# A change to a kernel

A Trainium2 kernel in Tile. Each change is traced through the code before it is run; then its result is given, and at the end why.

## The inputs

From the reference program:

~~~python
D_MODEL = 2048
BATCH = 1
SEQ = 256
DEPTH = 1
N_MIXERS = 3
N_HEADS = 16
HEAD_DIM = D_MODEL // N_HEADS
D_FF = 4 * D_MODEL
CONV_WIDTH = 31
MOBA_BLOCK = 256
MOBA_TOPK = 3
MOBA_Q_CHUNK = 16
FOX_Q_BLOCK = 128
NORM_EPS = 1e-6
NEG_INF = -1e30
LAYER_MIXERS = tuple(i % N_MIXERS for i in range(DEPTH))
N_CONV = LAYER_MIXERS.count(0)
N_MOBA = LAYER_MIXERS.count(1)
N_FOX = LAYER_MIXERS.count(2)
HEAD_DIM_2 = 128
N_HEADS_A = D_MODEL // 256
N_KV_A = max(1, N_HEADS_A // 4)
N_HEADS_B = D_MODEL // 256
GRID_W = 64
NA_ROWS = 8
NA_COLS = 16
Q_BLOCK = 128
ROPE_THETA = 10000.0
ROPE_AXIS_DIM = HEAD_DIM_2 // 2
D_FF_2 = -(-(8 * D_MODEL) // (3 * 256)) * 256
IN_SPLITS = (
    N_HEADS_A * HEAD_DIM_2,
    N_KV_A * HEAD_DIM_2,
    N_KV_A * HEAD_DIM_2,
    N_HEADS_B * HEAD_DIM_2,
    N_HEADS_B * HEAD_DIM_2,
    N_HEADS_B * HEAD_DIM_2,
    D_MODEL,
    D_MODEL,
)
D_IN = sum(IN_SPLITS)
_drawn_inputs = setup_inputs
def setup_inputs(seed=0):
    out = dict(first_inputs(seed))
    for name, value in second_inputs(seed + 1).items():
        if name != "x":
            out[name + "_2"] = value
    return out
def setup_inputs(seed=0):
    import zlib
    import numpy as np
    out = dict(_drawn_inputs(seed))
    spreads = {}
    factors = {'norm1_g': 4.596,
     'norm2_g': 3.33,
     'conv_b_in': 4.764,
     'conv_ln_g': 4.229,
     'conv_ln_b': 4.739,
     'conv_b_out': 2.927,
     'b_ada_2': 5.749,
     'norm1_w_2': 8.0,
     'q_norm_w_2': 8.0,
     'k_norm_w_2': 8.0,
     'nat_rpb_2': 51.242,
     'norm2_w_2': 6.909,
     'conv_dw_b': 3.667}
    for name, (base, spread) in spreads.items():
        noise = np.random.default_rng([zlib.crc32(name.encode()), seed]).standard_normal(out[name].shape)
        drawn = base * np.exp(spread * noise) if base else spread * noise
        out[name] = jnp.asarray(drawn.astype(out[name].dtype))
    for name, factor in factors.items():
        out[name] = (out[name] * factor).astype(out[name].dtype)
    return out
~~~

## The kernel

This version passes the check below. Parts that the changes do not touch are left out, as marked.

~~~python
import math
from contextlib import ExitStack, contextmanager
import numpy as np
import concourse.bass as bass
import concourse.tile as tile
from concourse import mybir
F32 = mybir.dt.float32
F32R = mybir.dt.float32r
AF = mybir.ActivationFunctionType
ALU = mybir.AluOpType
AX = mybir.AxisListType
P = 128
D = 2048
KB = D // P
S = 256
HD = 128
GRID_W = 64
NA_ROWS = 8
NA_COLS = 16
CONV_W = 31
D_FF = 8192
D_FF2 = 5632
EPS = 1e-6
SCALE = HD ** -0.5
FF_GROUPS = (16, 14, 14)
AHEAD = 1
CONV_PACE = 1.1
LN_STEPS = 6
WOUT_PACE = 1.2
MLP_PACE = 0.64
MERGE_PACE = 1.5
FFN_PACE = 0.18
QKV_PACE = 0.3
EARLY = 6
SLICES = 8
NATIVE = (8, 11, 14)
PE_CONV = (4, 10, 14, 15)
POOL_CONV = (1, 3, 5, 7, 9, 12)
NPROD = 8
NU = 7
PAD = 4
TAPS = 8
POOL_TAPS = 8
LAG = 2
RING = 6
QKV_ORDER = [8, 9, 10, 11, *range(8)] + [b + i for i in range(8) for b in (12, 20, 28)]
_VEC = [
    ("c", 16), ("c_2", 16), ("norm1_g", 16), ("norm2_g", 16), ("mod_b", 96),
    ("conv_b_in", 32), ("conv_dw_b", 16), ("conv_ln_g", 16), ("conv_ln_b", 16),
    ("conv_b_out", 16), ("norm1_w_2", 16), ("norm2_w_2", 16), ("b_ada_2", 96),
    ("final_w_2", 16), ("q_norm_w_2", 1), ("k_norm_w_2", 1), ("conv_dw_w", 16 * CONV_W),
    ("conv_pe_w", 32 * len(PE_CONV)),
]
VOFF = {}
_o = 0
for _n, _w in _VEC:
    VOFF[_n] = _o
    _o += _w
NVEC = _o
C_ID, C_COS, C_SIN, C_ROT, C_FLIP, C_MASK, C_REP, NCONST = 0, 128, 384, 640, 768, 896, 960, 992
class Builder:
    def __init__(self, ctx, tc, a):
        self.tc, self.nc, self.a = tc, tc.nc, a
        pool = lambda n, b, **k: ctx.enter_context(tc.tile_pool(name=n, bufs=b, **k))
        self.big = pool("big", 1)
        self.wp = pool("wp", 4)
        self.sp = pool("sp", 4)
        self.tp = pool("tp", 8)
        self.ps = pool("ps", 5, space=bass.MemoryType.PSUM)
        self.n = 0
# ... lines 71 to 73 left out
        self.between = None
        self.plan, self.ahead = self.weights(), []
    @contextmanager
    def in_order(self):
        block = self.nc.cur_bb.bb.instructions
        n = len(block)
        yield
        last = {}
        for i in block[n:]:
            if i.engine in last:
                self.tc.add_manual_dep(
                    i, last[i.engine],
                    mybir.DependencyInfo(mybir.DependencyClass.NoSync, mybir.DependencyReason.DATA),
                    reason="in_order")
            last[i.engine] = i.name
    def nm(self, s):
        self.n += 1
        return f"{s}_{self.n}"
    def t1(self, w=S):
        return self.tp.tile([P, w], F32, tag="t1", name=self.nm("t1"))
    def t2(self):
        return self.tp.tile([P, 2, S], F32, tag="t2", bufs=2, name=self.nm("t2"))
    def small(self, w=16):
        return self.tp.tile([P, w], F32, tag="sm", bufs=4, name=self.nm("sm"))
    def keep(self, shape, name):
        return self.big.tile(shape, F32, tag=name, name=name)
    def mmps(self):
        return self.ps.tile([P, 2 * S], F32, tag="mm", name=self.nm("mm"))
    def aux(self):
        return self.ps.tile([P, 2 * S], F32, tag="aux", bufs=3, name=self.nm("aux"))
    def vec(self, name, i=0, n=1):
        o = VOFF[name] + i
        return self.vecs[:, o:o + n]
    def split(self, hi, lo, src):
        self.nc.scalar.copy(hi, src)
        self.nc.vector.tensor_tensor(out=lo, in0=src, in1=hi, op=ALU.subtract)
    def weights(self):
        a = self.a
        out = []
        for j in range(EARLY, 16):
            out += [(a["conv_in"][16 + j], 16, j not in NATIVE), (a["conv_in"][j], 16)]
        out += [(a["conv_out"][j], 16) for j in range(16)]
        for g in range(4):
            out += [(a["w1"][g * 16 + j], 16) for j in range(16)]
            out += [(a["w2"][j][:, g * D:(g + 1) * D], 16) for j in range(16)]
        out += [(a["win"][b], 16) for b in QKV_ORDER]
        out += [(a["win"][b], 16) for b in (36, 52)]
        for j in range(16):
            if j < 15:
                out += [(a["win"][b + j + 1], 16) for b in (36, 52)]
            out.append((a["oab"][j], 16))
        out += [(a["wout"][j], 16) for j in range(16)]
        f0 = 0
        for n in FF_GROUPS:
            out += [((a["wg"] if j % 2 == 0 else a["wu"])[f0 + j // 2], 16) for j in range(2 * n)]
            out += [(a["wd"][j][:, f0 * P:(f0 + n) * P], n) for j in range(16)]
            f0 += n
        return out
    def take(self):
        while self.plan and len(self.ahead) <= AHEAD:
            self.ahead.append(self.load_w(*self.plan.pop(0)))
        return self.ahead.pop(0)
    def load_w(self, src, nk=16, parted=True):
        w = self.wp.tile([P, nk, P], F32, tag="wf", name=self.nm("wf"))
        self.nc.sync.dma_start(out=w, in_=src.rearrange("p (k c) -> p k c", c=P))
        if not parted:
            return w
        parts = []
        for k0 in range(0, nk, 8):
            n = min(8, nk - k0)
            wh = self.sp.tile([P, n, P], F32R, tag="wh", name=self.nm("wh"))
            wl = self.sp.tile([P, n, P], F32R, tag="wl", name=self.nm("wl"))
            self.nc.scalar.copy(wh, w[:, k0:k0 + n, :])
            if self.between:
                self.between()
            self.nc.vector.tensor_tensor(out=wl, in0=w[:, k0:k0 + n, :], in1=wh, op=ALU.subtract)
            parts.append((wh, wl))
        return parts
    def mm(self, ps, w, k, x, first, last):
        wh, wl = w[k // 8]
        h, l = wh[:, k % 8, :], wl[:, k % 8, :]
        full = x.rearrange("p a t -> p (a t)")
        def main():
            self.nc.tensor.matmul(ps, lhsT=h, rhs=full, start=first, stop=last, skip_group_check=True)
        def corr():
            self.nc.tensor.matmul(ps[:, :S], lhsT=l, rhs=x[:, 0, :], start=False, stop=False, skip_group_check=True)
        if last:
            corr()
            main()
        else:
            main()
            corr()
    def mm_one(self, w, x, nk):
        ps = self.mmps()
        for k in range(nk):
            wh, wl = w[k // 8]
            h, l = wh[:, k % 8, :], wl[:, k % 8, :]
            for i, (a, b) in enumerate(((h, 0), (h, 1), (l, 0))):
                self.nc.tensor.matmul(ps[:, :S], lhsT=a, rhs=x[:, k, b], start=(k == 0 and i == 0),
                                      stop=(k == nk - 1 and i == 2))
        return ps
    def mm_group(self, ws, x, ks, xs=None):
        xs = xs or ks
        pss = [self.mmps() for _ in ws]
        for i, (k, kx) in enumerate(zip(ks, xs)):
            for ps, w in zip(pss, ws):
                self.mm(ps, w, k, x[:, kx], i == 0, i == len(ks) - 1)
        return pss
    def linear(self, n, x, nk, evict, step=None, lead=3):
        j = 0
        while j < n:
            g = lead if j == 0 else 1
            g = min(g, n - j)
            ws = [self.take() for i in range(g)]
            pss = self.mm_group(ws, x, list(range(nk)))
            for i in range(g):
                evict(j + i, pss[i])
                if step:
                    step()
            j += g
    def total(self, ps, bias=None, out=None):
        nc = self.nc
        tb = self.t1()
        s = self.t1() if out is None else out
        if bias is None:
            nc.scalar.copy(tb, ps[:, S:])
        else:
            nc.scalar.activation(tb, ps[:, S:], AF.Identity, bias=bias)
        nc.vector.tensor_tensor(out=s, in0=ps[:, :S], in1=tb, op=ALU.add)
        return s
    def mod_part(self, src, part, cvec, bias, out):
        nc = self.nc
        H = D // 2
        red = self.small()
        for half in range(2):
            acc = self.wp.tile([P, H], F32, tag="acc", bufs=1, name=self.nm("acc"))
            c0 = part * D + half * H
            for k in range(0, KB, 2):
                w = self.wp.tile([P, 2, H], F32, tag="wf", name=self.nm("wm"))
                nc.sync.dma_start(out=w, in_=src[k * P:(k + 2) * P, c0:c0 + H].rearrange("(k p) c -> p k c", p=P))
                for i in range(2):
                    if k + i == 0:
                        nc.vector.tensor_scalar_mul(acc, w[:, 0], cvec[:, 0:1])
                    else:
                        nc.vector.scalar_tensor_tensor(out=acc, in0=w[:, i], scalar=cvec[:, k + i:k + i + 1], in1=acc,
                                                       op0=ALU.mult, op1=ALU.add)
                yield
            for g in range(2):
                tr = self.aux()
                for j in range(4):
                    nc.tensor.transpose(tr[:, j * P:(j + 1) * P], acc[:, (4 * g + j) * P:(4 * g + j + 1) * P],
                                        self.ident)
                nc.vector.tensor_reduce(out=red[:, 8 * half + 4 * g:8 * half + 4 * g + 4],
                                        in_=tr.rearrange("p (j k) -> p j k", k=P), op=ALU.add, axis=AX.X)
        nc.vector.tensor_add(out=out, in0=red, in1=bias)
        yield
    def mod_part_pe(self, src, part, cpad, bias, out):
        nc = self.nc
        row = self.aux()
        for k in range(KB):
            w = self.wp.tile([P, D], F32, tag="wf", name=self.nm("wm"))
            nc.sync.dma_start(out=w, in_=src[k * P:(k + 1) * P, part * D:(part + 1) * D])
            for j in range(4):
                nc.tensor.matmul(row[32 * j:32 * j + 32, :], lhsT=cpad[:, k], rhs=w[:, j * 512:(j + 1) * 512],
                                 start=(k == 0), stop=(k == KB - 1), skip_group_check=True)
            yield
        rows = self.t2().rearrange("p a t -> p (a t)")
        nc.scalar.copy(rows, row)
        tr = self.aux()
        for b in range(4):
            nc.tensor.transpose(tr[:, b * P:(b + 1) * P], rows[:, b * P:(b + 1) * P], self.ident)
        nc.vector.tensor_tensor(out=out.rearrange("p (j b) -> p j b", j=4),
                                in0=tr.rearrange("p (b j c) -> p j b c", b=4, j=4)[:, :, :, 0],
                                in1=bias.rearrange("p (j b) -> p j b", j=4), op=ALU.add)
        yield
    def run(self, gen):
        for _ in gen:
            pass
    def pace(self, rate, wait=0):
        self.rate, self.due = rate, -wait * rate
    def step(self, n=None):
        self.due += self.rate if n is None else n
        while self.due >= 1 and self.jobs:
            self.due -= 1
            while self.jobs:
                try:
                    next(self.jobs[0])
                    break
                except StopIteration:
                    self.jobs.pop(0)
        if not self.jobs:
            self.due = 0.0
    def flush(self):
        while self.jobs:
            self.step(1)
    def advance(self):
        for g in list(self.stages):
            try:
                next(g)
            except StopIteration:
                self.stages.remove(g)
    def rstd(self, ps, out=None):
        nc = self.nc
        v, y, t = self.t1(), self.t1(), self.t1()
        nc.scalar.activation(y, ps, AF.Abs_reciprocal_sqrt, bias=self.eps)
        nc.vector.tensor_scalar_add(v, ps, EPS)
        nc.vector.tensor_tensor(out=t, in0=y, in1=y, op=ALU.mult)
        nc.vector.scalar_tensor_tensor(out=t, in0=t, scalar=-0.5, in1=v, op0=ALU.mult, op1=ALU.mult)
        r = self.t1() if out is None else out
        nc.vector.scalar_tensor_tensor(out=r, in0=t, scalar=1.5, in1=y, op0=ALU.add, op1=ALU.mult)
        return r
    def warm_rsqrt(self, src):
        d = self.small(1)
        self.nc.scalar.activation(d, src, AF.Abs_reciprocal_sqrt, scale=0.0, bias=self.eps)
    def square_sum(self, ps, src, j):
        nc = self.nc
        if j == 0:
            self.sqs = self.tp.tile([P, S], F32, tag="sqs", bufs=1, name=self.nm("sqs"))
            nc.scalar.activation(self.sqs, src, AF.Square)
            return
        sq = self.t1()
        nc.scalar.activation(sq, src, AF.Square)
        if j < KB - 1:
            nc.vector.tensor_tensor(out=self.sqs, in0=self.sqs, in1=sq, op=ALU.add)
        if j == KB - 2:
            nc.tensor.matmul(ps, lhsT=self.ones_d, rhs=self.sqs, start=True, stop=False)
        if j == KB - 1:
            nc.tensor.matmul(ps, lhsT=self.ones_d, rhs=sq, start=False, stop=True)
    def sq_into(self, ps, src, first, last, ones=None):
        sq = self.t1()
        self.nc.scalar.activation(sq, src, AF.Square)
        self.nc.tensor.matmul(ps, lhsT=self.ones_d if ones is None else ones, rhs=sq, start=first, stop=last)
    def norm_to(self, dst, ps, a, b):
        nc = self.nc
        r = self.rstd(ps)
        for kb in range(KB):
            h = self.t1()
            nc.vector.scalar_tensor_tensor(out=h, in0=self.x[:, kb], scalar=a[:, kb:kb + 1], in1=r,
                                           op0=ALU.mult, op1=ALU.mult)
            nc.scalar.activation(dst[:, kb, 0], h, AF.Identity, bias=b[:, kb:kb + 1])
            nc.vector.scalar_tensor_tensor(out=dst[:, kb, 1], in0=h, scalar=b[:, kb:kb + 1], in1=dst[:, kb, 0],
                                           op0=ALU.add, op1=ALU.subtract)
    def gain(self, name, sc, g):
        t = self.keep([P, 16], name)
        self.nc.vector.scalar_tensor_tensor(out=t, in0=sc, scalar=1.0, in1=g, op0=ALU.add, op1=ALU.mult)
        return t
    def actHL(self, tag):
        return self.big.tile([P, KB, 2, S], F32R, tag=tag, name=self.nm(tag))
    def head_norm_rope(self, q, w):
        nc = self.nc
        ps = self.aux()
# ... lines 325 to 335 left out
    def tokens_first(self, v, out):
        nc = self.nc
        tr = self.aux()
        for kb in range(2):
            nc.tensor.transpose(tr[:, kb * P:(kb + 1) * P], v[:, kb * P:(kb + 1) * P], self.ident)
        nc.scalar.copy(out, tr[:, :S])
    def attend(self, q, k, v, dst, bias=None):
# ... lines 343 to 369 left out
        for kb in range(2):
# ... lines 371 to 376 left out
        for kb in range(2):
            nc.tensor.matmul(o[:, :S], lhsT=v[:, kb * P:(kb + 1) * P], rhs=pt[:, kb], start=(kb == 0), stop=(kb == 1))
        self.split(dst[:, 0], dst[:, 1], o[:, :S])
    def build(self):
        nc, a = self.nc, self.a
        pinned = ExitStack()
        pinned.enter_context(self.in_order())
        vecs = self.vecs = self.keep([P, NVEC], "vecs")
        const = self.keep([P, NCONST], "const")
# ... lines 386 to 393 left out
        mask = const[:, C_MASK:C_MASK + GRID_W]
        self.ones_d = self.keep([P, P], "ones_d")
        nc.vector.memset(self.ones_d, 1.0 / D)
        self.eps = self.keep([P, 1], "eps")
        nc.vector.memset(self.eps, EPS)
# ... lines 399 to 411 left out
        def mod_job_pe(i):
            return self.mod_part_pe(a["mod_w"], i - 2, cpad, self.vec("mod_b", i * 16, 16), mod(0, i))
        def mod_job(b, i):
            return self.mod_part(a["mod_w"] if b == 0 else a["w_ada"], i if b else i - 2, sc[:, b * 16:(b + 1) * 16],
                                 self.vec("mod_b" if b == 0 else "b_ada_2", i * 16, 16), mod(b, i))
        SH1, SC1, G1, SH2, SC2, G2 = range(6)
        front = self.big.tile([P, 2 * KB * S], F32, tag="uHL", name="front")
# ... lines 419 to 421 left out
        slots = self.big.tile([P, 4, D], F32, tag="m", name="slots")
        ring = [slots[:, n] for n in range(4)]
        ring += [front[:, KB * S + n * D:KB * S + (n + 1) * D] for n in range(RING - 4)]
        KS = KB // SLICES
        W = KS * P
        def load_mod(n):
            if n < 4 * SLICES:
                nc.sync.dma_start(out=ring[n % RING], in_=a["mod_a"][n // 4, n % 4])
        def load_early(s):
            out = []
            for c0, n in ((0, 8), (8, 4)):
                w = self.wp.tile([P, n * W], F32, tag="wf", name=self.nm("we"))
                nc.sync.dma_start(out=w, in_=a["cin0"][s][:, c0 * W:(c0 + n) * W])
                out += [w[:, q * W:(q + 4) * W] for q in range(0, n, 4)]
            return out
        def mod_slice(s):
            row = self.aux()
            for g in range(4):
                for i in range(4):
                    nc.tensor.matmul(row[32 * i:32 * i + 32, :], lhsT=cpad[:, 4 * g + i],
                                     rhs=ring[(4 * s + g) % RING][:, i * 512:(i + 1) * 512], start=(g == 0),
                                     stop=(g == 3), skip_group_check=True)
                load_mod(4 * s + g + RING)
            rows = self.t2().rearrange("p a t -> p (a t)")
            nc.scalar.copy(rows, row)
            return rows
        def scaled(s):
            for kb in range(s * KS, (s + 1) * KS):
                nc.vector.tensor_tensor(out=xn[:, kb], in0=x[:, kb], in1=r, op=ALU.mult)
        def h_slice(s, rows):
            tr = self.aux()
            for b in range(4):
                nc.tensor.matmul(tr[:, b:b + 1], lhsT=rows[:, b * P:(b + 1) * P], rhs=sel, start=(b == 0),
                                 stop=(b == 3), skip_group_check=True)
            k0 = s * KS
            scl, shf, av = mod(0, SC1)[:, k0:k0 + KS], mod(0, SH1)[:, k0:k0 + KS], a1[:, k0:k0 + KS]
            nc.vector.tensor_tensor(out=scl, in0=tr[:, :KS], in1=self.vec("mod_b", SC1 * 16 + k0, KS), op=ALU.add)
            nc.vector.scalar_tensor_tensor(out=av, in0=scl, scalar=1.0, in1=self.vec("norm1_g", k0, KS),
                                           op0=ALU.add, op1=ALU.mult)
            nc.vector.tensor_tensor(out=shf, in0=tr[:, KS:2 * KS], in1=self.vec("mod_b", SH1 * 16 + k0, KS),
                                    op=ALU.add)
            for kb in range(k0, k0 + KS):
                nc.scalar.activation(xn[:, kb], xn[:, kb], AF.Identity, scale=a1[:, kb:kb + 1],
                                     bias=mod(0, SH1)[:, kb:kb + 1])
                self.split(h[:, kb, 0], h[:, kb, 1], xn[:, kb])
        def split_early(w):
            wh = self.sp.tile([P, 4, KS, P], F32R, tag="wh", name=self.nm("wh"))
            wl = self.sp.tile([P, 4, KS, P], F32R, tag="wl", name=self.nm("wl"))
            self.split(wh.rearrange("p c k n -> p (c k n)"), wl.rearrange("p c k n -> p (c k n)"), w)
            return wh, wl
        def early(s, q, part, cs=range(4)):
            wh, wl = part
            for c in cs:
                i, half = divmod(4 * q + c, 2)
                dst = pairs[i][:, half * S:(half + 1) * S]
                for kk in range(KS):
                    k = s * KS + kk
                    for n, (w, b) in enumerate(((wh, 0), (wh, 1), (wl, 0))):
                        nc.tensor.matmul(dst, lhsT=w[:, c, kk], rhs=h[:, k, b],
                                         start=(k == 0 and n == 0 and half == 0),
                                         stop=(k == KB - 1 and n == 2 and half == 1), skip_group_check=True)
        pairs = [self.mmps() for i in range(EARLY - 1)] + [self.aux()]
        for n in range(4):
            load_mod(n)
        we = load_early(0)
        nc.sync.dma_start(out=const[:, :late_c], in_=a["const"][:, :late_c])
        we1 = load_early(1)
        for n in range(4, RING):
            load_mod(n)
        st = self.aux()
        for kb in range(KB):
            self.square_sum(st[:, :S], x[:, kb], kb)
        r = self.rstd(st[:, :S], out=self.tp.tile([P, S], F32, tag="rs", bufs=1, name="rs"))
        scaled(0)
        rows = mod_slice(0)
        parts = [split_early(we[0])]
        h_slice(0, rows)
        parts += [split_early(we[1]), split_early(we[2])]
        scaled(1)
        wait = []
        queues = {"dve": [], "pool": [], "pe": []}
        live = {}
        clock = [0]
        late, summed = [], []
        def into_mean(now):
            for due, i in [t for t in late if t[0] <= now]:
                late.remove((due, i))
                nc.tensor.matmul(mean[:, :S], lhsT=self.ones_d, rhs=co[:, i], start=not summed,
                                 stop=(len(summed) == KB - 1))
                summed.append(i)
        def tap(i, j):
            return self.vec("conv_dw_w", i * CONV_W + j)
        def done(i):
            late.append((clock[0] + LAG, i))
            del live[i % NU]
        def conv_pe(i, u):
            n = PE_CONV.index(i)
            wd, rep = wdiag[:, n % 2], reps[:, n % 2]
            wt = self.vec("conv_pe_w", 32 * n, 32)
            nc.vector.tensor_tensor(out=wd.rearrange("p (g c) -> p g c", c=32),
                                    in0=const[:, C_REP:C_REP + 32].unsqueeze(1).to_broadcast([P, 32, 32]),
                                    in1=wt.unsqueeze(2).to_broadcast([P, 32, 32]), op=ALU.mult)
            yield
            for gg in range(0, 4, 2):
                ps = self.mmps()
                for g in (gg, gg + 1):
                    for j in range(4):
                        nc.tensor.matmul(ps[32 * j:32 * j + 32, (g - gg) * S:(g - gg + 1) * S],
                                         lhsT=self.ident[:, 32 * g:32 * g + 32], rhs=u[:, PAD - j:PAD - j + S],
                                         start=(g == gg), stop=(g == gg + 1), skip_group_check=True)
                nc.scalar.copy(rep[:, gg * S:(gg + 2) * S], ps)
            yield
            acc = self.mmps()
            for q in range(8):
                for g in range(4):
                    w = wd[:, (8 * g + q) * 32:(8 * g + q + 1) * 32]
                    nc.tensor.matmul(acc[32 * g:32 * g + 32, 4 * q:S], lhsT=w,
                                     rhs=rep[:, g * S:(g + 1) * S - 4 * q], start=(q == 0), stop=(q == 7),
                                     skip_group_check=True)
            nc.scalar.activation(co[:, i], acc[:, :S], AF.Identity, bias=self.vec("conv_dw_b", i))
            done(i)
            yield
        def conv_pool(i, u):
            dst = co[:, i]
            nc.scalar.activation(dst, u[:, PAD:], AF.Identity, scale=tap(i, CONV_W - 1),
                                 bias=self.vec("conv_dw_b", i))
            for j in range(CONV_W - 2, -1, -1):
                s = CONV_W - 1 - j
                pr = prods[:, j % NPROD, :S - s]
                nc.scalar.activation(pr, u[:, PAD:PAD + S - s], AF.Identity, scale=tap(i, j))
                nc.gpsimd.tensor_tensor(out=dst[:, s:], in0=dst[:, s:], in1=pr, op=ALU.add)
                if j == 0:
                    done(i)
                yield
        def conv_dve(i, u):
            acc = self.mmps()[:, :S]
            nc.vector.tensor_scalar_mul(acc, u[:, PAD:], tap(i, CONV_W - 1))
            for j in range(CONV_W - 2, -1, -1):
                s = CONV_W - 1 - j
                nc.vector.scalar_tensor_tensor(out=acc[:, s:], in0=u[:, PAD:PAD + S - s], scalar=tap(i, j),
                                               in1=acc[:, s:], op0=ALU.mult, op1=ALU.add)
                if j == 0:
                    nc.scalar.activation(co[:, i], acc, AF.Identity, bias=self.vec("conv_dw_b", i))
                    done(i)
                yield
        def taps(**n):
            for name, count in n.items():
                q = queues[name]
                while q and count:
                    try:
                        next(q[0])
                        count -= 1
                    except StopIteration:
                        q.pop(0)
        def glu(i, a_ps, sg):
            while i % NU in live:
                taps(**{live[i % NU]: 1})
            u = us[:, i % NU]
            nc.vector.scalar_tensor_tensor(out=u[:, PAD:], in0=a_ps, scalar=self.vec("conv_b_in", i), in1=sg,
                                           op0=ALU.add, op1=ALU.mult)
            kind = "pe" if i in PE_CONV else "pool" if i in POOL_CONV else "dve"
            live[i % NU] = kind
            queues[kind].append({"pe": conv_pe, "pool": conv_pool, "dve": conv_dve}[kind](i, u))
        def early_glu(i):
            sg = self.t1()
            nc.scalar.activation(sg, pairs[i][:, :S], AF.Sigmoid, bias=self.vec("conv_b_in", i + 16))
            glu(i, pairs[i][:, S:], sg)
        for s in range(SLICES):
            more = s + 1 < SLICES
            early(s, 0, parts[0])
            if s + 2 < SLICES:
                we2 = load_early(s + 2)
# ... lines 594 to 596 left out
            if more:
                nxt = [split_early(we1[0]), split_early(we1[1])]
                rows = mod_slice(s + 1)
                early(s, 1, parts[1], (0, 1))
                h_slice(s + 1, rows)
                early(s, 1, parts[1], (2, 3))
                early(s, 2, parts[2])
                if s + 2 < SLICES:
                    scaled(s + 2)
                nxt.append(split_early(we1[2]))
                parts, we1 = nxt, we2
            else:
                room = self.big.tile([P, KB * S + NU * (PAD + S) + 8 * S], F32, tag="m", name="room")
                co = room[:, :KB * S].rearrange("p (k t) -> p k t", t=S)
                d0 = KB * S
                us = room[:, d0:d0 + NU * (PAD + S)].rearrange("p (n t) -> p n t", t=PAD + S)
                reps = room[:, d0 + NU * (PAD + S):].rearrange("p (n t) -> p n t", t=4 * S)
                d0 = KB * S
                prods = front[:, d0:d0 + NPROD * S].rearrange("p (n t) -> p n t", t=S)
                wdiag = front[:, d0 + NPROD * S:].rearrange("p (n t) -> p n t", t=4 * S)
                nc.vector.memset(us[:, :, :PAD], 0.0)
                early_glu(0)
                early_glu(1)
                early(s, 1, parts[1])
                early_glu(2)
                early_glu(3)
                early(s, 2, parts[2])
                w = self.take()
                early_glu(4)
                early_glu(5)
        self.jobs = [mod_job_pe(i) for i in (G1, SC2, SH2)]
        self.pace(CONV_PACE)
        mean = self.aux()
        self.between = lambda: taps(dve=2)
        def turn():
            clock[0] += 1
            self.step()
            taps(dve=TAPS - 4, pool=POOL_TAPS, pe=1)
            into_mean(clock[0])
        for i in range(EARLY, KB):
            sg = self.t1()
            if i in NATIVE:
                ps = self.mmps()
                for k in range(KB):
                    nc.tensor.matmul(ps[:, :S], lhsT=w[:, k], rhs=xn[:, k], start=(k == 0), stop=(k == KB - 1))
            else:
                ps = self.mm_one(w, h, KB)
            w = self.take()
            turn()
            nc.scalar.activation(sg, ps[:, :S], AF.Sigmoid, bias=self.vec("conv_b_in", i + 16))
            ps = self.mm_one(w, h, KB)
            if i < KB - 1:
                w = self.take()
            turn()
            glu(i, ps[:, :S], sg)
        self.between = None
        while any(queues.values()):
            clock[0] += 1
            taps(pe=1, dve=6, pool=4)
            into_mean(clock[0])
        into_mean(1 << 20)
        self.warm_rsqrt(sg[:, 0:1])
        while len(self.jobs) > 2:
            self.step(1)
        var = self.aux()
        mn = self.t1()
        nc.scalar.copy(mn, mean[:, :S])
        for kb in range(KB):
            (nc.gpsimd if kb % 8 in (2, 5, 7) else nc.vector).tensor_tensor(
                out=co[:, kb], in0=co[:, kb], in1=mn, op=ALU.subtract)
            self.sq_into(var[:, :S], co[:, kb], kb == 0, kb == KB - 1)
            if kb % 2:
                self.step(LN_STEPS / 8)
        r = self.rstd(var[:, :S])
        pinned.close()
        self.pace(WOUT_PACE)
        s = self.actHL("uHL")
        for kb in range(KB):
            nc.vector.tensor_tensor(out=co[:, kb], in0=co[:, kb], in1=r, op=ALU.mult)
            t = self.t1()
            nc.scalar.activation(t, co[:, kb], AF.Silu, scale=self.vec("conv_ln_g", kb),
                                 bias=self.vec("conv_ln_b", kb))
            self.split(s[:, kb, 0], s[:, kb, 1], t)
        def residual(j, ps, g, stat=None, part=None):
            if stat is not None and j == KB - 1:
                src = x[:, j]
                if part is not None:
                    src = part[:, j]
                    nc.vector.scalar_tensor_tensor(out=src, in0=src, scalar=g[:, j:j + 1], in1=x[:, j],
                                                   op0=ALU.mult, op1=ALU.add)
                t = self.t1()
                nc.vector.scalar_tensor_tensor(out=t, in0=ps[:, S:], scalar=g[:, j:j + 1], in1=src,
                                               op0=ALU.mult, op1=ALU.add)
                nc.vector.scalar_tensor_tensor(out=x[:, j], in0=ps[:, :S], scalar=g[:, j:j + 1], in1=t,
                                               op0=ALU.mult, op1=ALU.add)
                self.square_sum(stat, x[:, j], j)
                return
            t = self.total(ps)
            if part is not None:
                nc.vector.tensor_tensor(out=t, in0=t, in1=part[:, j], op=ALU.add)
            nc.vector.scalar_tensor_tensor(out=x[:, j], in0=t, scalar=g[:, j:j + 1], in1=x[:, j],
                                           op0=ALU.mult, op1=ALU.add)
            if stat is not None:
                self.square_sum(stat, x[:, j], j)
        def partial(j, ps, part, first):
            if first:
                self.total(ps, out=part[:, j])
            else:
                t = self.total(ps)
                nc.vector.tensor_tensor(out=part[:, j], in0=part[:, j], in1=t, op=ALU.add)
        g1 = self.keep([P, 16], "g1")
        nc.vector.tensor_scalar_add(g1, mod(0, G1), 1.0)
        st = self.aux()
        for j in range(16):
            ps = self.mm_one(self.take(), s, KB)
            t = self.t1()
            nc.scalar.activation(t, ps[:, :S], AF.Identity, bias=self.vec("conv_b_out", j))
            nc.vector.scalar_tensor_tensor(out=x[:, j], in0=t, scalar=g1[:, j:j + 1], in1=x[:, j],
                                           op0=ALU.mult, op1=ALU.add)
            self.square_sum(st[:, :S], x[:, j], j)
            self.step()
        self.flush()
        a2 = self.gain("a2", mod(0, SC2), self.vec("norm2_g", 0, 16))
        h = self.actHL("hHL")
        self.norm_to(h, st[:, :S], a2, mod(0, SH2))
        self.flush()
        self.jobs = [mod_job(0, G2)] + [mod_job(1, i) for i in (SC1, SH1, G1)]
        self.pace(MLP_PACE, 4)
        g2 = self.keep([P, 16], "g2")
        st = self.aux()
        ya = self.big.tile([P, KB, S], F32, tag="m", name="ya1")
        for g in range(4):
            u = self.actHL("uHL")
            def ev_up(j, ps, u=u):
                t, r, v = self.total(ps), self.t1(), self.t1()
                nc.scalar.activation(r, t, AF.Relu)
                nc.scalar.activation(v, r, AF.Square)
                self.split(u[:, j, 0], u[:, j, 1], v)
            self.linear(16, h, KB, ev_up, step=self.step,
                        lead=3 if g == 0 else 1)
            if g < 3:
                self.linear(16, u, KB, lambda j, ps, g=g: partial(j, ps, ya, g == 0), step=self.step, lead=1)
            else:
                self.flush()
                nc.vector.tensor_scalar_add(g2, mod(0, G2), 1.0)
                self.linear(16, u, KB, lambda j, ps: residual(j, ps, g2, st[:, :S], ya), lead=1)
        self.flush()
        a3 = self.gain("a3", mod(1, SC1), self.vec("norm1_w_2", 0, 16))
        h = self.actHL("hHL")
        self.norm_to(h, st[:, :S], a3, mod(1, SH1))
        NB = 8 * 6 * GRID_W
        att = self.big.tile([P, NB + 19 * S], F32, tag="m", name="att")
# ... lines 749 to 753 left out
        def build_bias():
            for hh in range(8):
                raw = self.t2().rearrange("p a t -> p (a t)")[:, :6 * GRID_W]
                for rl in range(2):
                    src = bass.AP(tensor=rpb.tensor, offset=(hh * 15 + 5 - rl) * 127, ap=[[1, 64], [127, 6], [1, 64]])
                    nc.sync.dma_start(out=raw[rl * 64:(rl + 1) * 64].rearrange("p (i c) -> p i c", i=6), in_=src)
                yield
                ps = self.aux()
                nc.tensor.matmul(ps[:, :6 * GRID_W], lhsT=self.flip, rhs=raw, start=True, stop=True)
                nc.vector.tensor_tensor(out=bias[:, hh], in0=ps[:, :6 * GRID_W].rearrange("p (i c) -> p i c", i=6),
                                        in1=mask.unsqueeze(1).to_broadcast([P, 6, GRID_W]), op=ALU.add)
        y = self.actHL("uHL")
        self.stages = [build_bias()]
        def value(t, out):
            self.tokens_first(t, out)
            yield
        def gqa(i):
            yield from self.attend(qg[:, i], kv[:, i // 4], kv[:, 2 + i // 4], y[:, i])
        def nat(t, i):
            v = vr[:, i % 3]
            self.tokens_first(t, v)
            bb = bias[:, i].rearrange("p i c -> p (i c)")
            yield from self.attend(qk[:, i % 2, 0], qk[:, i % 2, 1], v, y[:, 8 + i],
                                   bias=(bb[:, 2 * GRID_W:6 * GRID_W], bb[:, :4 * GRID_W]))
        def ev_qkv(j, ps):
            blk = QKV_ORDER[j]
            new = None
            if blk < 10:
                t = qg[:, blk] if blk < 8 else kv[:, blk - 8]
                self.total(ps, out=t)
                new = self.head_norm_rope(t, self.vec("q_norm_w_2" if blk < 8 else "k_norm_w_2"))
            elif blk < 12:
                new = value(self.total(ps), kv[:, blk - 8])
            elif blk < 28:
                n, i = (blk - 12) // 8, (blk - 12) % 8
                self.total(ps, out=qk[:, i % 2, n])
                if n:
                    new = gqa(i)
            else:
                new = nat(self.total(ps), blk - 28)
            self.advance()
            if new is not None:
                self.stages.append(new)
        self.jobs = [mod_job(1, SC2), mod_job(1, SH2)]
        self.pace(QKV_PACE)
        self.linear(len(QKV_ORDER), h, KB, ev_qkv, step=self.step)
        m = self.actHL("m")
        def gates(j):
            out = []
            for b in (36 + j, 52 + j):
                g = self.t1()
                nc.scalar.activation(g, self.total(self.mm_group([self.take()], h, list(range(16)))[0]),
                                     AF.Sigmoid)
                out.append(g)
                self.advance()
            return out
        nxt = gates(0)
        for j in range(16):
            sa, sb = nxt
            if j < 15:
                nxt = gates(j + 1)
            while self.stages:
                self.advance()
            w = self.take()
            oa = self.total(self.mm_group([w], y, list(range(8)))[0])
            nc.vector.tensor_tensor(out=sa, in0=sa, in1=oa, op=ALU.mult)
            ob = self.total(self.mm_group([w], y, list(range(8, 16)))[0])
            nc.vector.tensor_tensor(out=sb, in0=sb, in1=ob, op=ALU.mult)
            nc.vector.tensor_tensor(out=sa, in0=sa, in1=sb, op=ALU.add)
            self.split(m[:, j, 0], m[:, j, 1], sa)
            self.step(MERGE_PACE)
        self.flush()
        self.warm_rsqrt(sb[:, 0:1])
        st = self.aux()
        self.linear(16, m, KB,
                    lambda j, ps: residual(j, ps, mod(1, G1), st[:, :S]), lead=1)
# ... lines 830 to 833 left out
        self.pace(FFN_PACE, 4)
        st = self.aux()
        ya = self.big.tile([P, KB, S], F32, tag="m", name="ya2")
        f0 = 0
        for gi, n in enumerate(FF_GROUPS):
            u = self.actHL("uHL")
            tmp = {}
            def ev_ff(j, ps, u=u, tmp=tmp):
                t = self.total(ps)
                if j % 2 == 0:
                    g = self.t1()
                    nc.scalar.activation(g, t, AF.Silu)
                    tmp[j] = g
                else:
                    g = tmp.pop(j - 1)
                    v = self.t1()
                    nc.vector.tensor_tensor(out=v, in0=t, in1=g, op=ALU.mult)
                    self.split(u[:, j // 2, 0], u[:, j // 2, 1], v)
# ... lines 852 to 858 left out
                def ev_last(j, ps):
                    residual(j, ps, mod(1, G2), st[:, :S], ya)
                    if j < KB - 1:
                        nc.scalar.activation(ya[:, j], x[:, j], AF.Identity, scale=self.vec("final_w_2", j))
# ... lines 863 to 866 left out
        k0 = 0
# ... lines 868 to 876 left out
def _constants():
# ... lines 878 to 894 left out
    c[:, C_REP:C_REP + 32] = np.tile(np.eye(32, dtype=f), (4, 1))
    c[:, C_MASK:C_MASK + GRID_W] = np.where((kc >= cs) & (kc < cs + NA_COLS), 0.0, -1e30)
    return c
def _blocks(w):
    k, n = w.shape
    return np.ascontiguousarray(w.reshape(k // P, P, n // P, P).transpose(2, 1, 0, 3)).reshape(n // P, P, k)
def _slices(w):
    n = D // SLICES
    v = w[:, :2 * D].reshape(4, 4, P, 2, SLICES, n)[:, :, :, ::-1]
    return np.ascontiguousarray(v.transpose(4, 0, 2, 1, 3, 5)).reshape(SLICES, 4, P, 8 * n)
def _early(blocks):
    order = [b + i for i in range(EARLY) for b in (KB, 0)]
    v = blocks[order].reshape(2 * EARLY, P, SLICES, KB // SLICES, P)
    return np.ascontiguousarray(v.transpose(2, 1, 0, 3, 4)).reshape(SLICES, P, -1)
def _packed_taps(w, b):
    v = np.pad(w[::-1, b * P:(b + 1) * P], ((0, 1), (0, 0)))
    return np.ascontiguousarray(v.reshape(8, 4, 4, 32).transpose(1, 3, 2, 0)).reshape(P, 32)
# ... lines 912 to 944 left out
def kernel(**inputs):
# ... lines 946 to 950 left out
    for name, arr in arrays.items():
        a[name] = nc.dram_tensor(f"in_{name}_dram", arr.shape, mybir.dt.from_np(arr.dtype), kind="ExternalInput").ap()
    a["out"] = nc.dram_tensor("out_0_dram", (P, KB * S), F32, kind="ExternalOutput").ap()
# ... lines 954 to 959 left out
~~~

## The check

Each version is built for the chip and then run in the instruction-level simulator with its race detector on. The run must end, and the outputs must be finite and agree with the reference within bounds. A version can fail by a data race, a semaphore race, a deadlock, NaN or inf, wrong values, a read of memory that it has not written, or a refusal by the build. The simulator fills memory that was never written with NaN and refuses most reads of bytes that still belong to an earlier tile. Tile gives a tile its slot at its first write; tiles of one tag take their slots in the order in which the code first writes them, while other ready work may be reordered; a deadlock over slots is found when the kernel is built. The race detector takes semaphore waits and drains, with what follows from them, as order. Queue order serves between TensorE's matmuls and transposes, except in the row-tile case below; on another engine it does not order a compute instruction's write after an earlier compute instruction's read, whatever the distance. It also counts as data races, when nothing orders them, two engines on one PSUM bank and 32-partition quadrant, reads included; two matmuls from different row tiles of one tiling mode into one bank and quadrant; and two Pool instructions in which different Q7 cores both read or both write the same 16 partitions, the cores being counted from each operand's start partition. A wait on an engine's compute instruction covers its earlier compute instructions. Most reads of SBUF or PSUM bytes last written under another tensor's name are refused, padding included.

## Change 1, to the kernel above

~~~diff
--- before.py
+++ after.py
@@ -25,7 +25,8 @@
 FF_GROUPS = (16, 14, 14)
 AHEAD = 1
 CONV_PACE = 1.1
-LN_STEPS = 6
+FILL = 6
+PILOT = 8
 WOUT_PACE = 1.2
 MLP_PACE = 0.64
 MERGE_PACE = 1.5
@@ -34,13 +35,13 @@
 EARLY = 6
 SLICES = 8
 NATIVE = (8, 11, 14)
-PE_CONV = (4, 10, 14, 15)
+PE_CONV = (4, 14, 15)
 POOL_CONV = (1, 3, 5, 7, 9, 12)
 NPROD = 8
 NU = 7
 PAD = 4
-TAPS = 8
-POOL_TAPS = 8
+TAPS = 10
+POOL_TAPS = 9
 LAG = 2
 RING = 6
 QKV_ORDER = [8, 9, 10, 11, *range(8)] + [b + i for i in range(8) for b in (12, 20, 28)]
@@ -112,7 +113,7 @@
         out = []
         for j in range(EARLY, 16):
             out += [(a["conv_in"][16 + j], 16, j not in NATIVE), (a["conv_in"][j], 16)]
-        out += [(a["conv_out"][j], 16) for j in range(16)]
+        out += [(a["conv_out"][j], 16, j >= 3) for j in range(16)]
         for g in range(4):
             out += [(a["w1"][g * 16 + j], 16) for j in range(16)]
             out += [(a["w2"][j][:, g * D:(g + 1) * D], 16) for j in range(16)]
@@ -502,13 +503,28 @@
         queues = {"dve": [], "pool": [], "pe": []}
         live = {}
         clock = [0]
-        late, summed = [], []
+        late, summed, squares, centred = [], [], [], [0]
         def into_mean(now):
             for due, i in [t for t in late if t[0] <= now]:
                 late.remove((due, i))
                 nc.tensor.matmul(mean[:, :S], lhsT=self.ones_d, rhs=co[:, i], start=not summed,
                                  stop=(len(summed) == KB - 1))
                 summed.append(i)
+                if len(summed) == PILOT:
+                    nc.scalar.activation(pilot, mean[:, :S], AF.Identity, scale=float(KB) / PILOT)
+                if len(summed) >= PILOT:
+                    for b in summed if len(summed) == PILOT else [i]:
+                        centre(b)
+        def centre(i):
+            nc.vector.tensor_tensor(out=co[:, i], in0=co[:, i], in1=pilot, op=ALU.subtract)
+            sq = self.t1()
+            nc.scalar.activation(sq, co[:, i], AF.Square)
+            squares.append(sq)
+        def into_var():
+            while squares:
+                centred[0] += 1
+                nc.tensor.matmul(var[:, :S], lhsT=self.ones_d, rhs=squares.pop(0), start=(centred[0] == 1),
+                                 stop=(centred[0] == KB))
         def tap(i, j):
             return self.vec("conv_dw_w", i * CONV_W + j)
         def done(i):
@@ -626,7 +642,9 @@
                 early_glu(5)
         self.jobs = [mod_job_pe(i) for i in (G1, SC2, SH2)]
         self.pace(CONV_PACE)
-        mean = self.aux()
+        both = self.aux()
+        mean, var = both[:, :S], both[:, S:]
+        pilot = self.tp.tile([P, S], F32, tag="rs", bufs=1, name="pilot")
         self.between = lambda: taps(dve=2)
         def turn():
             clock[0] += 1
@@ -648,35 +666,63 @@
             if i < KB - 1:
                 w = self.take()
             turn()
+            if i == KB - 1:
+                first = [self.take()]
             glu(i, ps[:, :S], sg)
         self.between = None
         while any(queues.values()):
             clock[0] += 1
             taps(pe=1, dve=6, pool=4)
+            self.step(1)
             into_mean(clock[0])
+            into_var()
         into_mean(1 << 20)
         self.warm_rsqrt(sg[:, 0:1])
+        into_var()
+        dm = self.t1()
+        nc.vector.scalar_tensor_tensor(out=dm, in0=pilot, scalar=-1.0, in1=mean, op0=ALU.mult, op1=ALU.add)
+        d2 = self.t1()
+        nc.vector.tensor_tensor(out=d2, in0=dm, in1=dm, op=ALU.mult)
+        v = self.t1()
+        nc.vector.tensor_tensor(out=v, in0=var, in1=d2, op=ALU.subtract)
+        self.step(FILL)
         while len(self.jobs) > 2:
             self.step(1)
-        var = self.aux()
-        mn = self.t1()
-        nc.scalar.copy(mn, mean[:, :S])
+        r = self.rstd(v)
         for kb in range(KB):
-            (nc.gpsimd if kb % 8 in (2, 5, 7) else nc.vector).tensor_tensor(
-                out=co[:, kb], in0=co[:, kb], in1=mn, op=ALU.subtract)
-            self.sq_into(var[:, :S], co[:, kb], kb == 0, kb == KB - 1)
-            if kb % 2:
-                self.step(LN_STEPS / 8)
-        r = self.rstd(var[:, :S])
-        pinned.close()
+            (nc.gpsimd if kb >= 10 else nc.vector).tensor_tensor(out=co[:, kb], in0=co[:, kb], in1=dm,
+                                                                 op=ALU.subtract)
         self.pace(WOUT_PACE)
         s = self.actHL("uHL")
+        def half(w, k0):
+            wh = self.sp.tile([P, 8, P], F32R, tag="wh", name=self.nm("wh"))
+            wl = self.sp.tile([P, 8, P], F32R, tag="wl", name=self.nm("wl"))
+            self.split(wh, wl, w[:, k0:k0 + 8, :])
+            return wh, wl
+        ws = first + [self.take(), self.take()]
+        parts = [half(ws[0], 0), half(ws[1], 0), half(ws[2], 0), half(ws[0], 8)]
+        pss = [self.mmps() for i in range(3)]
+        def product(i, part, k):
+            h, l = part[0][:, k % 8, :], part[1][:, k % 8, :]
+            for n, (w, b) in enumerate(((h, 0), (h, 1), (l, 0))):
+                nc.tensor.matmul(pss[i][:, :S], lhsT=w, rhs=s[:, k, b], start=(k == 0 and n == 0),
+                                 stop=(k == KB - 1 and n == 2))
         for kb in range(KB):
             nc.vector.tensor_tensor(out=co[:, kb], in0=co[:, kb], in1=r, op=ALU.mult)
             t = self.t1()
             nc.scalar.activation(t, co[:, kb], AF.Silu, scale=self.vec("conv_ln_g", kb),
                                  bias=self.vec("conv_ln_b", kb))
             self.split(s[:, kb, 0], s[:, kb, 1], t)
+            if kb < 8:
+                for i in range(3):
+                    product(i, parts[i], kb)
+            else:
+                product(0, parts[3], kb)
+                if kb == 9:
+                    parts += [half(ws[1], 8), half(ws[2], 8)]
+                for k in {9: (), 10: (8, 9), 11: (10, 11)}.get(kb, (kb,) if kb > 11 else ()):
+                    for i in (1, 2):
+                        product(i, parts[3 + i], k)
         def residual(j, ps, g, stat=None, part=None):
             if stat is not None and j == KB - 1:
                 src = x[:, j]
@@ -708,13 +754,15 @@
         nc.vector.tensor_scalar_add(g1, mod(0, G1), 1.0)
         st = self.aux()
         for j in range(16):
-            ps = self.mm_one(self.take(), s, KB)
+            ps = pss[j] if j < 3 else self.mm_one(self.take(), s, KB)
             t = self.t1()
             nc.scalar.activation(t, ps[:, :S], AF.Identity, bias=self.vec("conv_b_out", j))
             nc.vector.scalar_tensor_tensor(out=x[:, j], in0=t, scalar=g1[:, j:j + 1], in1=x[:, j],
                                            op0=ALU.mult, op1=ALU.add)
             self.square_sum(st[:, :S], x[:, j], j)
             self.step()
+            if j == 2:
+                pinned.close()
         self.flush()
         a2 = self.gain("a2", mod(0, SC2), self.vec("norm2_g", 0, 16))
         h = self.actHL("hHL")
~~~

### Trace

1. Hunks in order.
   - Constants: `LN_STEPS` goes, `FILL` and `PILOT = 8` arrive. Block 10 moves from PE to DVE convolution. `TAPS = 10`, `POOL_TAPS = 9`.
   - `weights`: the first three conv_out loads become unparted (tag "wf" only).
   - `into_mean` gains a pilot copy and `centre`. `centre` writes `co`, and squares into "t1" tiles kept in `squares`. `into_var` consumes them on TensorE.
   - `mean` and `var` become the two halves of one aux bank. `pilot` takes tag "rs".
   - `first = [self.take()]` in the last trip. The drain loop calls `step(1)` and `into_var()`.
   - The LayerNorm tail is rebuilt with `dm`, `d2`, `v`, and a GpSimd subtract for kb >= 10.
   - Three conv_out products are interleaved with the SiLU loop (tags "wh", "wl", "mm").
   - `ps = pss[j]` for j < 3; `pinned.close()` moves to j == 2.

2. Constants and queues. With `PE_CONV = (4, 14, 15)` the DVE list is 0, 2, 6, 8, 10, 11, 13; the pool list is 1, 3, 5, 7, 9, 12. A DVE or pool block takes 30 taps and calls `done(i)` on the thirtieth. A PE block takes three. `wdiag[:, n % 2]` gets n = 0, 1, 2. The vecs layout width follows `len(PE_CONV)`; `_layout` is left out, so its packing is not judged.

3. Tap rates. `turn()` gives DVE 6, pool 9, PE 1. A parted load inside `take` adds two `between` calls of 2 taps, so 4 more. The loads of gates 8, 11 and 14 are unparted and add none. The first `take` came before `between` was set and loaded two weights, so trip i = 6 loads gate 7 and value 7.

4. DVE totals after each turn, clock T: T1 10, T2 20, T3 26 (gate 8 adds none), T4 36, T5 46, T6 56, T7 66, T8 76, T9 82, T10 92, T11 102, T12 112, T13 122. Block 0 reaches 30 in the take before T4, so at clock 3, due 5. Block 2 reaches 60 before T7, clock 6, due 8. Block 6 reaches 90 in T10, due 12. Block 8 reaches 120 in T13, due 15.

5. Pool totals are 9T: block 1 ends at T4 (due 6), block 3 at T7 (due 9), block 5 at T10 (due 12), block 7 at T14 (due 16). PE block 4 ends at T3 (due 5). The forced taps in `glu` add nothing here: slot 0 is free at glu(7), slot 1 at glu(8), slot 2 at glu(9), slot 3 at glu(10), slot 5 at glu(12).

6. `summed` therefore grows: T5 two (4 and 0), T6 three, T8 four, T9 five, T12 seven, T15 eight. T15 is the first turn of trip i = 13, well inside the main loop. There `len(summed) == PILOT` holds, and `for b in summed` calls `centre` eight times.

7. How long do those squares live? Each `sq = self.t1()` is written by the Square activation and read only by the matmul in `into_var`. `t1` uses pool "tp" with `pool("tp", 8)` and no own `bufs`, so tag "t1" has 8 slots. Does `turn` call `into_var`? Its body is `clock[0] += 1`, `self.step()`, `taps(...)`, `into_mean(clock[0])`; it does not. The first call stands in `while any(queues.values())`, after trip 15. So eight squares take all eight slots.

8. The next "t1" write is `nc.scalar.activation(sg, ps[:, :S], AF.Sigmoid, ...)` of trip 13, after that turn. `sg` was named earlier, but takes its slot at this write, as the ninth tile. It must wait for the first square's reader. Block 7's square at T16 queues behind it too.

9. Could that reader be moved forward? It is a TensorE instruction, and `in_order` chains every instruction of an engine with `add_manual_dep` while `pinned` is open, which now lasts until j == 2. Between T15 and `into_var` TensorE has the products of trips 13 to 15, and `conv_pe(14)`, whose matmuls read `u`. `u` is written in `glu(14, ...)`, which reads trip 14's `sg`, itself a later "t1" tile. Hence var matmul -> conv_pe(14) matmuls -> glu(14) -> sg of 14 -> a "t1" slot -> var matmul. Independently, each product's "mm" tile waits on the Sigmoid that writes `sg`, with 5 slots. The cycle closes: a slot deadlock, found when the kernel is built.

10. Would slack in the count save it? The eighth sum would have to slip past trip 15's last `sg` write after T19. It occurs at T15, four turns earlier, so a miscount of a turn changes nothing.

11. Shared bank: `mean` uses `start=not summed`, `var` uses `start=(centred[0] == 1)` on the other half. The Trainium skill (PSUM page) says a starting matmul clears the written bits of the whole 2 KiB bank in the quadrants written. The first `into_var` runs while queues hold blocks, so later mean matmuls with start=False would overwrite the partial mean instead of adding. `dm` and `v` would then be wrong. This is a second fault, reachable only if the build succeeds.

12. Pilot arithmetic: scale 16/8 turns the partial sum over D into a mean of eight blocks; `v = var - dm*dm` and the later subtraction of `dm` are algebraically right. `pilot` takes tag "rs" after `r` had its last read in `scaled`, so that slot is free. `dm` subtract reads two SBUF operands on GpSimd, legal; the d2 subtract has one PSUM input, legal.

13. Tail products: `parts` holds four wh/wl pairs in "sp" with 4 buffers each. `parts += [half(ws[1], 8), half(ws[2], 8)]` at kb == 9 follows all readers of parts 0 to 2, which end at kb 7. For kb 9, `.get` gives `()`; 10 gives 8, 9; 11 gives 10, 11; then kb itself only, for 12 to 15. Blocks 8 to 15 are each multiplied once. `ws` holds three "wf" tiles with one or so ahead, within 4. These close.

14. Weighing: the "t1" cycle is certain on every schedule and is met at build time, before any value exists. The bank-sharing fault would come later. The forecast is a deadlock.

Verdict before the run: it deadlocks (chance of passing: 3 in 100).

### Result

The version deadlocked.

~~~text
DeadlockException: Deadlock detected!
Tile wf_272_2874 (needed by I-2875, InstDMACopy from kernel.py::139) is waiting for a slot of tag 'wf' of pool 'wp' (bufs=4); all of that tag's slots are held by wf_242_2598, wf_253_2706, wf_263_2775, wm_270_2793.
Tile t1_240_2548 (needed by I-2656, InstActivation from kernel.py::664) is waiting for a slot of tag 't1' of pool 'tp' (bufs=8); all of that tag's slots are held by t1_244_2633, t1_245_2636, t1_246_2639, t1_247_2642, t1_248_2645, t1_249_2648, t1_250_2651, t1_251_2654.
If the tiles on a line above must be live at the same time, raise bufs= for their tag or give some of them another tag.
  line 1002, in kernel: with tile.TileContext(nc) as tc, ExitStack() as ctx:
~~~

## Trying a fix

Steps 7 to 9 found this: `t1_240` is the `sg` written after that turn, and `t1_244` to `t1_251` are the eight squares. The `wf_272` line follows from the stall. `turn` must call `into_var` after `into_mean`, before that write; step 11's clearing start must go too.

~~~diff
--- before.py
+++ after.py
@@ -509,5 +509,5 @@
                 late.remove((due, i))
                 nc.tensor.matmul(mean[:, :S], lhsT=self.ones_d, rhs=co[:, i], start=not summed,
-                                 stop=(len(summed) == KB - 1))
+                                 stop=(len(summed) == KB - 1), skip_group_check=True)
                 summed.append(i)
                 if len(summed) == PILOT:
@@ -524,6 +524,6 @@
             while squares:
                 centred[0] += 1
-                nc.tensor.matmul(var[:, :S], lhsT=self.ones_d, rhs=squares.pop(0), start=(centred[0] == 1),
-                                 stop=(centred[0] == KB))
+                nc.tensor.matmul(var[:, :S], lhsT=self.ones_d, rhs=squares.pop(0), start=False,
+                                 stop=(centred[0] == KB), skip_group_check=True)
         def tap(i, j):
             return self.vec("conv_dw_w", i * CONV_W + j)
@@ -652,4 +652,5 @@
             taps(dve=TAPS - 4, pool=POOL_TAPS, pe=1)
             into_mean(clock[0])
+            into_var()
         for i in range(EARLY, KB):
             sg = self.t1()
@@ -700,5 +701,5 @@
             self.split(wh, wl, w[:, k0:k0 + 8, :])
             return wh, wl
-        ws = first + [self.take(), self.take()]
+        ws = first + [self.take(), self.ahead.pop(0)]
         parts = [half(ws[0], 0), half(ws[1], 0), half(ws[2], 0), half(ws[0], 8)]
         pss = [self.mmps() for i in range(3)]
~~~

Each turn now frees its squares before `sg` is written, and the first mean matmul alone clears the shared bank. A hidden fault is mended too: the second `self.take()` prefetched parted conv_out 3, whose two `wh` tiles plus four halves exceed four slots; `ahead.pop(0)` loads nothing. The main risks are reading the open mean group for `pilot`, and left-out lines. Counts of t1, wf, mm and aux otherwise fit. Chance of passing: 80 in 100.

The patched version passed the check.

The run confirms that the four edits together build and pass; it tests none alone, so the `start=False`, `skip_group_check` and `ahead.pop(0)` hunks are not proven singly, and the patched version was not run on a chip. The patch cures the fault for the check. "Each turn now frees its squares before `sg` is written" is false: a trip's second turn follows its Sigmoid. If the eighth sum fell there, `sg` and eight squares would want nine slots, and the last square would wait for the `into_var` matmul of an earlier square. That matmul needs no later square, so by the printed code this is a wait and not a cycle. Given up is the prefetch of conv_out 3.

## Why change 1 failed

The rule that decides the case is that a tile takes its slot at its first write and gives it back after its last reader. The first half comes from the check's text, and the message shows the eight squares, whose matmuls have not run, holding the slots; the queue order comes from `in_order` in the code. Before the change each square went through `sq_into`, which issued its matmul at once, so no list of unread "t1" tiles could grow.

Further faults stood behind the first, and none was run alone. A parted load takes its "wh" and "wl" slots when `take()` prefetches it, so it counts against the halves written later, though its reader comes only at j = 3. By the PSUM page of the Trainium skill, two open accumulation groups in one bank and quadrant may have at most one starting matmul, the first issued there; the other group's first matmul then finds its bits clear and overwrites.

On a chip. The build stops while the instructions are being ordered, so no program exists and nothing reaches a chip.

On a chip. The build stops while the instructions are being ordered, so no program exists and nothing reaches a chip.

The trace in hindsight. Steps 7 to 9 decided it, and the recounted taps and `summed` of steps 4 to 6 agree.

Step 13 is false: "parts holds four wh/wl pairs in "sp" with 4 buffers each" and "These close" leave out conv_out[3]. With its two pairs, six are wanted from four slots, a further slot deadlock that was not run. The patched version avoids it, since `self.ahead.pop(0)` loads nothing.

Step 11's fault, not run alone, holds by the code and the PSUM page. The patched version lacks it: `into_var` uses `start=False`, and the first mean matmul clears the bank's bits.

Step 2 rightly left `_layout` unjudged.

To carry over. When a change collects tiles in a list for a later matmul, count every tile of their tag that is written, and not yet given back, before the first reader in the pinned order, against the tag's slots. Include other tiles of the tag, such as `sg` here, and those of a prefetch.
